# A change to a kernel

A Trainium2 kernel in raw Bass. Each change is traced through the code before it is run; then its result is given, and at the end why.

## The inputs

From the reference program:

~~~python
D_MODEL = 2048
BATCH = 1
SEQ = 256
DEPTH = 2
N_HEADS = 32
HEAD_DIM = 64
SWA_KV_HEADS = 4
SWA_WINDOW = 128
Q_BLOCK = 128
NSA_KV_HEADS = 4
CMP_LEN = 32
CMP_STRIDE = 16
CMP_HIDDEN = 512
SEL_LEN = 64
SEL_TOPK = 16
NSA_WINDOW = 512
D_FF = 5632
CONV_WIDTH = 3
RMS_EPS = 1e-6
MASK_VALUE = -1e30
FORCE_VALUE = 1e30
N_MIXERS = 2
N_SWA_LAYERS = (DEPTH + 1) // 2
N_NSA_LAYERS = DEPTH // 2
SWA_IN = N_HEADS * HEAD_DIM + 2 * SWA_KV_HEADS * HEAD_DIM
NSA_IN = N_HEADS * HEAD_DIM + 6 * NSA_KV_HEADS * HEAD_DIM + 3 * N_HEADS
F32 = jnp.float32
kernel_name = 'hybrid_swa_sink_nsa_convffn'
_drawn_inputs = setup_inputs
def setup_inputs(seed: int = 0) -> dict:
    key = jax.random.key(seed)
    ks = iter(jax.random.split(key, 32))
    def rnd(shape, scale):
        return jax.random.normal(next(ks), shape, jnp.float32) * scale
    HD = N_HEADS * HEAD_DIM
    return {
        'x': rnd((BATCH, SEQ, D_MODEL), 1.0),
        'norm_g': 1.0 + rnd((DEPTH, 4, D_MODEL), 0.02),
        'swa_w_in': rnd((N_SWA_LAYERS, D_MODEL, SWA_IN), D_MODEL ** -0.5),
        'swa_b_in': rnd((N_SWA_LAYERS, SWA_IN), 0.02),
        'swa_sinks': rnd((N_SWA_LAYERS, N_HEADS), 0.5),
        'swa_w_o': rnd((N_SWA_LAYERS, HD, D_MODEL), HD ** -0.5),
        'swa_b_o': rnd((N_SWA_LAYERS, D_MODEL), 0.02),
        'nsa_w_in': rnd((N_NSA_LAYERS, D_MODEL, NSA_IN), D_MODEL ** -0.5),
        'nsa_cmp_pe': rnd((N_NSA_LAYERS, 2, CMP_LEN, HEAD_DIM), 0.1),
        'nsa_cmp_w1': rnd((N_NSA_LAYERS, 2, CMP_LEN * HEAD_DIM, CMP_HIDDEN), (CMP_LEN * HEAD_DIM) ** -0.5),
        'nsa_cmp_b1': rnd((N_NSA_LAYERS, 2, CMP_HIDDEN), 0.02),
        'nsa_cmp_w2': rnd((N_NSA_LAYERS, 2, CMP_HIDDEN, HEAD_DIM), CMP_HIDDEN ** -0.5),
        'nsa_cmp_b2': rnd((N_NSA_LAYERS, 2, HEAD_DIM), 0.02),
        'nsa_w_o': rnd((N_NSA_LAYERS, HD, D_MODEL), HD ** -0.5),
        'ffn_w_gate': rnd((DEPTH, D_MODEL, D_FF), D_MODEL ** -0.5),
        'ffn_w_up': rnd((DEPTH, D_MODEL, D_FF), D_MODEL ** -0.5),
        'ffn_conv_w': rnd((DEPTH, CONV_WIDTH, D_FF), CONV_WIDTH ** -0.5),
        'ffn_conv_b': rnd((DEPTH, D_FF), 0.02),
        'ffn_w_down': rnd((DEPTH, D_FF, D_MODEL), D_FF ** -0.5),
    }
def setup_inputs(seed=0):
    import zlib
    import numpy as np
    out = dict(_drawn_inputs(seed))
    spreads = {}
    factors = {'nsa_cmp_b1': 6.862, 'nsa_cmp_b2': 4.131, 'ffn_conv_b': 3.557}
    for name, (base, spread) in spreads.items():
        noise = np.random.default_rng([zlib.crc32(name.encode()), seed]).standard_normal(out[name].shape)
        drawn = base * np.exp(spread * noise) if base else spread * noise
        out[name] = jnp.asarray(drawn.astype(out[name].dtype))
    for name, factor in factors.items():
        out[name] = (out[name] * factor).astype(out[name].dtype)
    return out
~~~

## The kernel

This version passes the check below. Parts that the changes do not touch are left out, as marked.

~~~python
from contextlib import ExitStack
import numpy as np
import concourse.bass as bass
from concourse import mybir
F32 = mybir.dt.float32
F32R = mybir.dt.float32r
ALU = mybir.AluOpType
ACT = mybir.ActivationFunctionType
P = 128
S = 256
D = 2048
F = 5632
HD = 64
NH = 32
GROUPS = 4
HPG = NH // GROUPS
KT = D // P
FT = F // P
UNIT = 512
UT = UNIT // P
NF = F // UNIT
CK = 2
CW = CK * UNIT
RING = 4
CH = KT // CK
# ... lines 26 to 28 left out
CMP_LEN, CMP_STRIDE = 32, 16
NC = (S - CMP_LEN) // CMP_STRIDE + 1
EPS = 1e-6
FAR = 1e30
NO_KEY = 1e20
CAUSAL = S // 2 * 3
TT = S // P
NP = 16
# ... lines 37 to 42 stand in the diff
LAST_SLOT = 47
PAIR_ORDER = [(0, c) for c in range(6)] + [(1, c) for c in range(6)] + [(0, 6), (0, 7), (1, 6), (1, 7)]
IDLE_PRODUCTS = 11
FIRST_PRODUCTS = (9, 2, 3)
OUT_PARTS = [(0, 2), (2, 4), (4, 6), (6, 7), (7, 8)]
def first_chunk(u):
# ... lines 49 to 59 stand in the diff
        return [(i, "swa") for i in range(HPG)]
    return [(0, "cmp")] + [(2 * p + h, k) for p in range(HPG // 2) for k in ("sel", "win") for h in range(2)]
def attention_pairs(layer):
    if layer == 0:
        return [(2 * n, 2 * n + 1) for n in range(HPG // 2)]
    return [(0,)] + [(2 * n + 1, 2 * n + 2) for n in range(HPG)]
def attention_steps(layer):
# ... lines 67 to 70 left out
    for k in range(2 * (GROUPS * per + LAG + 1)):
        m, h = divmod(k, 2)
        if m < last:
            slot = FIRST_SLOT + k * slots // (2 * per)
        else:
            slot = (GROUPS - 1) * slots + FIRST_SLOT + (k - 2 * last) * (LAST_SLOT - FIRST_SLOT) // final
# ... lines 77 to 79 left out
def build_program(nc, x, gains, stream, b_in, b_o, sinks, conv, pe, b1, w2, b2k, b2v, w_gates, out):
    with ExitStack() as ctx:
        def sb(name, shape, dt=F32, c=ctx):
            return c.enter_context(nc.sbuf_tensor(name, [P] + shape if isinstance(shape, list) else shape, dt))
        def sem(name):
            return ctx.enter_context(nc.semaphore(name))
        sets = [ctx.enter_context(nc.psum_tensor(f"set{i}", [P, UT, 512], F32)) for i in range(2)]
        ps_scores = [sets[1][:, 0, :], sets[1][:, 1, :]]
        ps_turned = sets[1][:, 2, :]
        ps_o = sets[1][:, 3, :]
        norm_banks = [sets[0], sets[1], sets[0], sets[1], sets[1]]
        raw = sb("raw", [RING, CW])
        whi = sb("whi", [RING, CW], F32R)
        wlo = sb("wlo", [RING, CW], F32R)
        x_sb = sb("x_sb", [CH, TT, FC])
        half = sb("half", [2, UT, S])
        ones = sb("ones", [P])
        ident = sb("ident", [P])
        fold = sb("fold", [HD])
        diag = sb("diag", [TT, P])
        rnorm = sb("rnorm", [S])
# ... lines 101 to 113 left out
        b1_sb = sb("b1_sb", [2, UT])
        b2k_sb = sb("b2k_sb", [1])
        b2v_sb = sb("b2v_sb", [HD])
# ... lines 117 to 120 left out
            hs = sb("hs", [KT, 2 * S], F32R, c)
# ... lines 122 to 136 left out
        with ExitStack() as c:
# ... lines 138 to 142 left out
                wg_split = sb("wg_split", [KT, 2, 96], F32R, c2)
# ... lines 144 to 149 left out
                block_f = sb("block_f", [KT, GROUPS * NC], F32, c2)
            with ExitStack() as c2:
                z_sb = sb("z_sb", [UNIT], F32, c2)
            sb("hold_q", [UT * S], F32, c)
            with ExitStack() as c2:
                k_raw = sb("k_raw", [2, 2, S], F32, c2)
                v_raw = sb("v_raw", [2, 2, S], F32, c2)
# ... lines 157 to 160 left out
            v_nat = sb("v_nat", [2, TT, S], F32, c)
            kc_all = sb("kc_all", [GROUPS * 2 * NP], F32, c)
            vc_all = sb("vc_all", [GROUPS * HD], F32, c)
            repeat = sb("repeat", [HPG * NP], F32, c)
            vc_rep = sb("vc_rep", [GROUPS * HD], F32, c)
            own_head = sb("own_head", [HPG], F32, c)
            gates = sb("gates", [TT, 96], F32, c)
            dist = sb("dist", [CAUSAL], F32, c)
            bias = sb("bias", [HPG, CAUSAL], F32, c)
# ... lines 170 to 174 left out
                wg_raw = sb("wg_raw", [KT, 96], F32, c2)
# ... lines 176 to 181 left out
            gate_t = sb("gate_t", [S], F32, c)
            low_c = sb("low_c", [TT, HPG], F32, c)
            sum_c = sb("sum_c", [TT, HPG], F32, c)
            with ExitStack() as c2:
                cmp_h = sb("cmp_h", [2, UT, GROUPS * NC], F32, c2)
                w2k_sb = sb("w2k_sb", [UT, P], F32, c2)
                w2v_sb = sb("w2v_sb", [UT, HD], F32, c2)
# ... lines 189 to 193 left out
        raw_in = [sem(f"raw_in{i}") for i in range(RING)]
        hi_ready, lo_ready, chunk_used = sem("hi_ready"), sem("lo_ready"), sem("chunk_used")
        half_ready, evacuated = sem("half_ready"), sem("evacuated")
        const_in, late_in, filled = sem("const_in"), sem("late_in"), sem("filled")
# ... lines 198 to 202 left out
        rows_made, x_copied, kv_biased = sem("rows_made"), sem("x_copied"), sem("kv_biased")
        prepared = sem("prepared")
        x_half, x_half_turned, h_hi_half, h_half = sem("x_half"), sem("x_half_turned"), sem("h_hi_half"), sem("h_half")
        x_ready, x_turned, h_hi_ready, h_ready = sem("x_ready"), sem("x_turned"), sem("h_hi_ready"), sem("h_ready")
        x_squared, y_squared, total_sq = sem("x_squared"), sem("y_squared"), sem("total_sq")
        root_ready, r_ready, diag_ready = sem("root_ready"), sem("r_ready"), sem("diag_ready")
        r_spread, rnorm_ready = sem("r_spread"), sem("rnorm_ready")
        y_first, y_scaled = sem("y_first"), sem("y_scaled")
        k_dup_ready, v_turned, v_ready = sem("k_dup_ready"), sem("v_turned"), sem("v_ready")
        bias_ready = sem("bias_ready")
        scores_ready, scores_read, exp_ready = sem("scores_ready"), sem("scores_read"), sem("exp_ready")
        total_ready, recip_ready, probs_ready = sem("total_ready"), sem("recip_ready"), sem("probs_ready")
        probs_turned, turned_copied = sem("probs_turned"), sem("turned_copied")
        o_ready, o_hi_ready, o_read = sem("o_ready"), sem("o_hi_ready"), sem("o_read")
# ... lines 217 to 223 stand in the diff
        gate_half, gate_summed, gate_scaled = sem("gate_half"), sem("gate_summed"), sem("gate_scaled")
        gate_turned, q_first = sem("gate_turned"), sem("q_first")
        cmp_probs = sem("cmp_probs")
        vc_rep_done, vc_done = sem("vc_rep_done"), sem("vc_done")
        cmp_made, vc_rep_ready, v_staged, cmp_step = sem("cmp_made"), sem("vc_rep_ready"), sem("v_staged"), sem("cmp_step")
        summed, ffn_scaled = sem("summed"), sem("ffn_scaled")
        passed_dve, passed_pool = sem("passed_dve"), sem("passed_pool")
        out_ready, out_done = sem("out_ready"), sem("out_done")
        N_CONST = 9
        def items_before(layer, g=0):
# ... lines 234 to 254 left out
        def bias_made(layer, g, i, kind):
            if layer == 0:
                return HPG * g + i + 1
            before = bias_before(layer) + (HPG + 1) * g
            if g == 0:
                return before + (HPG + 1 if kind == "cmp" else i + 1)
# ... lines 261 to 269 stand in the diff
        def before_in_set(u):
            for v in range(u - 1, -1, -1):
                if set_of(v) == set_of(u):
                    return v
            return None
        block = ctx.enter_context(nc.Block())
        @block.sync
        def _(sp):
# ... lines 278 to 296 left out
            for dst, src in consts:
                sp.dma_start(dst, src).then_inc(const_in, 16)
            turns = stream.rearrange("(n s) p c -> n s p c", s=RING)
            def fetch_run(lo, hi):
                with sp.Fori(0, (hi - lo) // RING) as n:
                    for s in range(RING):
                        sp.wait_ge(lo_ready, n * RING + (lo - RING + s + 1))
                        sp.dma_start(raw[:, s, :], turns[n + lo // RING, s]).then_inc(raw_in[s], 16)
            def fetch_outputs(o):
                for n, (k, c) in enumerate(PAIR_ORDER):
                    g = first_chunk(o) + n
                    sp.wait_ge(lo_ready, g - RING + 1)
# ... lines 309 to 315 stand in the diff
                sp.wait_ge(out_ready, hi)
                sp.dma_start(out[:, lo * CK:hi * CK], out_f[:, lo * CK:hi * CK]).then_inc(out_done, 16)
            sp.wait_ge(out_done, 16 * len(OUT_PARTS))
        @block.gpsimd
        def _(pool):
            nc.gpsimd.memset(ones[:], 1.0).then_inc(filled, 1)
            nc.gpsimd.memset(eps[:], EPS).then_inc(filled, 1)
            nc.gpsimd.memset(ident[:], 0.0).then_inc(filled, 1)
# ... lines 324 to 435 left out
        def _(pe):
# ... lines 437 to 538 left out
            def h_waits(n):
                def waits(c):
# ... lines 541 to 558 left out
            def warm_up(k):
                for _ in range(FIRST_PRODUCTS[k]):
                    mm(sets[1][:, UT - 1, 0:P], ones[:], ones[:], start=True, stop=True)
            def spread_r(n):
                if n == 0:
                    pe.wait_ge(post_in, 32)
                    nc.tensor.transpose(norm_banks[0][0:5 * KT, UT - 1, S:S + P], post_sb[:].rearrange("p a b -> p (a b)"),
                                        ident[:])
# ... lines 567 to 605 stand in the diff
                items = attention_items(layer)
                q0 = (Q0, Q1)[layer]
                at = attention_steps(layer)[host]
                def scores(m):
                    i, kind = pair_item(layer, m)
                    g = group_pair(layer, m)[0]
# ... lines 612 to 618 stand in the diff
                            pe.wait_ge(evacuated, UT * (q0 + g) + p + 1)
                            for t in range(TT):
                                ins = mm(b[:, t * P + p * 2 * NP:t * P + (p + 1) * 2 * NP], qg[:, p, t * P:(t + 1) * P],
# ... lines 622 to 624 left out
                    if kind == "swa":
                        pe.wait_ge(evacuated, UT * (q0 + g) + i // 2 + 1)
                    which = 1 if kind == "win" else 0
# ... lines 628 to 680 left out
            def turn_values(which, b):
                for tt in range(TT):
                    for f in range(2):
# ... lines 684 to 765 stand in the diff
            for layer in range(2):
                q0, o0, ff, dn = ((Q0, O0, FF0, DN0), (Q1, O1, FF1, DN1))[layer]
                n = 2 * layer
                if layer == 0:
# ... lines 770 to 773 left out
                    warm_up(1)
                    unit(KV0, hs, waits=h_waits(n))
                else:
# ... lines 777 to 788 stand in the diff
                pe.wait_ge(v_ready, 1 if layer == 0 else 3)
                for g in range(GROUPS - 1):
                    q_unit(q0 + 1 + g, tile_before=attention(layer, g))
# ... lines 792 to 829 left out
        def _(act):
            A = nc.scalar.activation
            def split(g0, more=0, turn=0):
                slot = g0 % RING
                act.wait_ge(raw_in[slot], turn + 16 * (g0 // RING + 1))
                if g0 >= RING:
                    act.wait_ge(chunk_used, more + (g0 - RING + 1))
                A(whi[:, slot, :], raw[:, slot, :], ACT.Copy).then_inc(hi_ready, 1)
# ... lines 838 to 853 left out
            def unit(u, evac, lp=None, done=RING, after_split=None, norm_next=False):
                more, turn, _ = loop_terms(lp)
                n = CHF if (DN0 <= u < DN0 + 4 or u >= DN1) else CH
                g0 = first_chunk(u)
                last = u == UNITS - 1
                for c in range(done, n + (0 if last else RING - 1)):
                    split(g0 + c, more, turn)
                    if after_split:
                        after_split(c)
                evac()
                if not norm_next:
                    split(g0 + n + RING - 1, more, turn)
# ... lines 866 to 923 left out
            def after_q0_split(c):
                if c in (RING + 2, RING + 3):
                    bias_kv(c - RING - 2)
# ... lines 927 to 1016 left out
            for layer in range(2):
                q0, o0, ff, dn = ((Q0, O0, FF0, DN0), (Q1, O1, FF1, DN1))[layer]
                if layer == 0:
                    first_norm()
                else:
                    prenorm(2, 4, KC1)
                    def kc_evac():
                        act.dma_start(wg_raw[:], w_gates).then_inc(late_in, 16)
                        act.dma_start(w2k_sb[:, :, 0:HD], w2[:, 0]).then_inc(late_in, 16)
                        act.dma_start(w2k_sb[:, :, HD:P], w2[:, 0]).then_inc(late_in, 16)
# ... lines 1027 to 1060 stand in the diff
                        A(v_nat[:, 0].rearrange("p a b -> p (a b)"), sets[1][:, 0, :], ACT.Copy).then_inc(v_ready, 1)
                        return
                    act.wait_ge(gate_turned, 1)
                    act.wait_ge(kc_done, 1)
                    A(gates[:].rearrange("p a b -> p (a b)"), ps_turned[:, S:S + TT * 96], ACT.Exp,
                      scale=-1.0).then_inc(gate_exp, 1)
                    act.wait_ge(cmp_made, 1)
# ... lines 1068 to 1073 left out
                    act.wait_ge(vc_done, 1)
                    A(vc_all[0:NC, :], ps_o[0:NC, 0:S], ACT.Copy).then_inc(vc_ready, 1)
                def q_bias(u):
                    if layer == 1:
                        return
                    for t in range(UT):
                        act.wait_ge(prepared, 2)
# ... lines 1081 to 1098 stand in the diff
                    attention_unit(q0 + 1 + g, lambda: q_bias(q0 + 1 + g), attention(layer, g))
                n = 2 * layer
                act.wait_ge(chunk_used, first_chunk(o0))
                act.wait_ge(rows_made, 16)
# ... lines 1103 to 1139 left out
        def _(dve):
            V = nc.vector
            def split(g0, more=0):
                slot = g0 % RING
                dve.wait_ge(hi_ready, more + (g0 + 1))
                V.tensor_tensor(wlo[:, slot, :], raw[:, slot, :], whi[:, slot, :].bitcast(F32),
                                ALU.subtract).then_inc(lo_ready, 1)
            def loop_terms(lp):
                return (lp[0] * lp[1], lp[0] * lp[2]) if lp else (0, 0)
            def unit(u, evac, lp=None, done=RING, after_split=None, norm_next=False):
                more, _ = loop_terms(lp)
                n = CHF if (DN0 <= u < DN0 + 4 or u >= DN1) else CH
                g0 = first_chunk(u)
                last = u == UNITS - 1
                for c in range(done, n + (0 if last else RING - 1)):
                    split(g0 + c, more)
                    if after_split:
                        after_split(c)
                evac()
                if not norm_next:
                    split(g0 + n + RING - 1, more)
            def add_halves(u, dst, lp=None, scale=None, width=S):
                _, more_e = loop_terms(lp)
                st = set_of(u)
                for t in range(UT):
                    dve.wait_ge(half_ready, more_e + (halves_before(u) + t + 1))
                    b, h = sets[st][:, t, width:2 * width], half[:, st, t, 0:width]
                    if scale is None:
                        ins = V.tensor_tensor(dst(t), h, b, ALU.add)
                    else:
                        ins = V.scalar_tensor_tensor(dst(t), b, scale, h, ALU.mult, ALU.add)
                    ins.then_inc(evacuated, 1)
# ... lines 1172 to 1233 left out
            def row_of_r(tiles):
                return rnorm[:].unsqueeze(1).to_broadcast([P, tiles, S])
# ... lines 1236 to 1315 left out
            def times_r(u, t, k):
                dve.wait_ge(evacuated, UT * (u + 1))
                V.tensor_tensor(t, t, row_of_r(t.shape[1]), ALU.mult).then_inc(summed, 1)
                dve.wait_ge(summed, k)
# ... lines 1320 to 1407 left out
            def output_pair(u, evacs, step):
                g0 = first_chunk(u)
                for tile in range(len(PAIR_ORDER) * UT):
                    if tile <= LAST_SLOT:
                        step(tile)
                    if tile >= UT and tile % UT == 2:
                        split(g0 + RING + tile // UT - 1)
                        if tile // UT == 14:
# ... lines 1416 to 1423 stand in the diff
                ins.then_inc(k_dup_ready, 1)
            def build_blocks(n):
                for j in range(GROUPS):
                    hp = (j % 2) * HD
                    for par in range(2):
                        a = kc_raw[hp:hp + HD, n, j // 2, par:par + 1]
                        kv = bass.AP(tensor=a.tensor, offset=a.offset, ap=[a.ap[0], [2, KT], [CMP_STRIDE, NC]])
                        emb = pe_sb[hp:hp + HD, n, par:CMP_LEN:2].unsqueeze(2).to_broadcast([HD, KT, NC])
                        ins = V.tensor_tensor(block_f[par * HD:(par + 1) * HD, :, j * NC:(j + 1) * NC], kv, emb, ALU.add)
                ins.then_inc(block_built, 1)
            for layer in range(2):
                q0, o0, ff, dn = ((Q0, O0, FF0, DN0), (Q1, O1, FF1, DN1))[layer]
                if layer == 0:
                    first_norm()
                else:
                    def kc_evac():
                        spread_to_rnorm(2)
                        add_halves(KC1, lambda t: kc_raw[:, t // 2, t % 2, :])
# ... lines 1442 to 1474 stand in the diff
                        if half_unit == 0:
                            dve.wait_ge(q_first, GROUPS * layer + g + 1)
                        else:
                            dve.wait_ge(chunk_used, first_chunk(u) + CH)
                        bank = sets[0][:, 2 * (g % 2) + half_unit, :]
# ... lines 1480 to 1493 stand in the diff
                output_pair(o0, [y_evac(o0 + k, n, k) for k in range(2)], attention(layer, GROUPS - 1))
                for k in range(2, 4):
                    unit(o0 + k, y_evac(o0 + k, n, k), norm_next=k == 3)
                norms(n, o0 + 3, 4 * layer + 2, ff)
                def ffn_pair(ff, lp, f, first=False):
# ... lines 1499 to 1501 left out
                    def evac():
                        if first:
                            spread_to_rnorm(2 * layer + 1)
                            V.memset(gate_in[:, :, 0:2], 0.0).then_inc(cleared, 1)
                            dve.wait_ge(cleared, 1 + layer)
                        add_halves(ff, lambda t: gate_in[:, t, 2:], lp)
# ... lines 1508 to 1556 left out
    for layer in range(2):
# ... lines 1558 to 1564 left out
    stream = np.concatenate([p.reshape(-1, P, CW) for p in parts])
# ... lines 1566 to 1592 left out
~~~

## The check

Each version is built for the chip and then run in the instruction-level simulator with its race detector on. The run must end, and the outputs must be finite and agree with the reference within bounds. A version can fail by a data race, a semaphore race, a deadlock, NaN or inf, wrong values, a read of memory that it has not written, or a refusal by the build. The simulator fills memory that was never written with NaN and refuses most reads of bytes that still belong to an earlier tile.

## Change 1, to the kernel above

~~~diff
--- before.py
+++ after.py
@@ -37,6 +37,10 @@
 KV0, Q0, O0, FF0, DN0 = 0, 1, 5, 9, 31
 KC1, KS1, KW1, WK1, WV1, Q1, O1, FF1, DN1 = 35, 36, 37, 38, 39, 40, 44, 48, 70
 UNITS = 74
+MIXED = [(KS1, c) for c in range(4)] + [(u, c + d) for c in range(4) for u, d in ((KS1, 4), (WK1, 0))]
+MIXED += [(u, c + d) for c in range(4) for u, d in ((KW1, 0), (WK1, 4))]
+MIXED += [v for c in range(4) for v in ((KW1, c + 4), (WV1, 2 * c), (WV1, 2 * c + 1))]
+MIXED += [(Q1, c) for c in range(8)]
 LAG = 2
 TURNED_SUMS = 3
 FIRST_SLOT = 3
@@ -49,11 +53,17 @@
     longer = min(max(u - DN0, 0), 4) + min(max(u - DN1, 0), 4)
     return CH * u + (CHF - CH) * longer
 CHUNKS = first_chunk(UNITS)
+MIXED_AT = first_chunk(KS1)
+def used_up(u, c=CH - 1):
+    return MIXED_AT + MIXED.index((u, c)) + 1
+def freed_by(u, c=CH - 1):
+    return MIXED.index((u, c)) + RING
 def end_of(u):
     return first_chunk(u) + 14 if u in (O0, O1) else first_chunk(u + 1)
 def halves_before(u):
     without = [b for base in (O0, DN0, O1, DN1) for b in range(base, base + 4)]
     without += [b for base in (Q0, Q1) for b in range(base, base + GROUPS)]
+    without += [KS1, KW1, WK1, WV1]
     return UT * sum(v not in without for v in range(u))
 def attention_items(layer):
     if layer == 0:
@@ -217,7 +227,7 @@
         cw_ready, conv_step, gate_ready = sem("cw_ready"), sem("conv_step"), sem("gate_ready")
         hid_f, hid_hi, hid_ready = sem("hid_f"), sem("hid_hi"), sem("hid_ready")
         block_built, block_hi, block_ready = sem("block_built"), sem("block_hi"), sem("block_ready")
-        pads_ready, z_folded = sem("pads_ready"), sem("z_folded")
+        pads_ready, z_ready, z_folded = sem("pads_ready"), sem("z_ready"), sem("z_folded")
         cmp_h_ready, cleared = sem("cmp_h_ready"), sem("cleared")
         wg_hi, wg_ready, kc_done, gate_dot, kc_ready = sem("wg_hi"), sem("wg_ready"), sem("kc_done"), sem("gate_dot"), sem("kc_ready")
         vc_ready, gate_exp, gate_plus, gates_ready = sem("vc_ready"), sem("gate_exp"), sem("gate_plus"), sem("gates_ready")
@@ -261,9 +271,9 @@
             return before + (1 if kind == "cmp" else i + 2)
         PAIRS = [GROUPS * len(attention_pairs(layer)) for layer in range(2)]
         def set_of(u):
-            if u in (KV0, KC1, KW1, WV1):
+            if u in (KV0, KC1):
                 return 1
-            if Q0 <= u <= O0 or Q1 <= u <= O1 or u in (KS1, WK1):
+            if Q0 <= u <= O0 or KS1 <= u <= O1:
                 return 0
             base = next(b for b in (DN1, FF1, O1, DN0, FF0, O0) if u >= b)
             return (u - base) % 2
@@ -309,7 +319,12 @@
                     sp.dma_start(raw[:, g % RING, :], stream[first_chunk(o + k) + c]).then_inc(raw_in[g % RING], 16)
             fetch_run(2 * RING, first_chunk(O0))
             fetch_outputs(O0)
-            fetch_run(first_chunk(O0 + 2), first_chunk(O1))
+            fetch_run(first_chunk(O0 + 2), MIXED_AT)
+            for n, (u, c) in enumerate(MIXED):
+                g = MIXED_AT + n
+                sp.wait_ge(lo_ready, g - RING + 1)
+                sp.dma_start(raw[:, g % RING, :], stream[first_chunk(u) + c]).then_inc(raw_in[g % RING], 16)
+            fetch_run(MIXED_AT + len(MIXED), first_chunk(O1))
             fetch_outputs(O1)
             fetch_run(first_chunk(O1 + 2), CHUNKS)
             for n, (lo, hi) in enumerate(OUT_PARTS):
@@ -567,39 +582,42 @@
                 pe.wait_ge(diag_ready, n + 1)
                 mm(norm_banks[n][:, UT - 1, 0:S], ones[:], diag[:].rearrange("p a b -> p (a b)"), start=True,
                    stop=True).then_inc(r_spread, 1)
+            def q_chunk(u, c, g, banks, tile_before=None):
+                slot = g % RING
+                for j in range(CK):
+                    kt = CK * c + j
+                    r = hs[:, kt, :]
+                    if kt == KT - 1:
+                        turns = [(t, i) for t in range(UT) for i in range(3)]
+                    else:
+                        turns = [(t + a, i) for t in (0, 1) for i in range(3) for a in (0, 2)]
+                    for n, (t, i) in enumerate(turns):
+                        if tile_before and n % 6 == 0:
+                            tile_before(c * UT + j * CK + n // 6)
+                        if kt == 0 and n == 0:
+                            if u in (Q0 + 1, KW1):
+                                pe.wait_ge(rnorm_ready, 1 if u < KW1 else 3)
+                            if u in (Q1, Q1 + 1):
+                                pe.wait_ge(evacuated, UT * ((KS1 if u == Q1 else KW1) + 1))
+                            elif u in (Q0 + 2, Q0 + 3, Q1 + 2, Q1 + 3):
+                                pe.wait_ge(evacuated, UT * (u - 1))
+                        if j == 0 and n == 0:
+                            pe.wait_ge(lo_ready, g + 1)
+                        cols = slice(j * UNIT + t * P, j * UNIT + (t + 1) * P)
+                        w = (wlo if i == 2 else whi)[:, slot, cols]
+                        ins = mm(sets[0][:, banks[t // 2], (t % 2) * S:(t % 2 + 1) * S], w, r[:, S:2 * S] if i == 1 else r[:, 0:S],
+                                 start=kt == 0 and i == 0 and t % 2 == 0, stop=kt == KT - 1 and i == 2 and t % 2 == 1)
+                        if kt == KT - 1 and (t, i) == (1, 2) and u not in (KS1, KW1):
+                            ins.then_inc(q_first, 1)
+                ins.then_inc(chunk_used, 1)
+            def q_banks(u):
+                second = u == KW1 or (u - (Q0 if u < O0 else Q1)) % 2 == 1 and u != KS1
+                return [2, 3] if second else [0, 1]
             def q_unit(u, waits=None, tile_before=None, after_chunk=None):
-                g = (u - Q0) if u < O0 else (u - Q1)
-                banks = [2 * (g % 2), 2 * (g % 2) + 1]
                 for c in range(CH):
                     if waits:
                         waits(c)
-                    slot = (first_chunk(u) + c) % RING
-                    for j in range(CK):
-                        kt = CK * c + j
-                        r = hs[:, kt, :]
-                        if kt == KT - 1:
-                            turns = [(t, i) for t in range(UT) for i in range(3)]
-                        else:
-                            turns = [(t + a, i) for t in (0, 1) for i in range(3) for a in (0, 2)]
-                        for n, (t, i) in enumerate(turns):
-                            if tile_before and n % 6 == 0:
-                                tile_before(c * UT + j * CK + n // 6)
-                            if kt == 0 and n == 0:
-                                if u == Q0 + 1:
-                                    pe.wait_ge(rnorm_ready, 1)
-                                if g >= 2:
-                                    pe.wait_ge(evacuated, UT * (u - 1))
-                                elif u == Q1:
-                                    pe.wait_ge(evacuated, UT * (WK1 + 1))
-                            if j == 0 and n == 0:
-                                pe.wait_ge(lo_ready, first_chunk(u) + c + 1)
-                            cols = slice(j * UNIT + t * P, j * UNIT + (t + 1) * P)
-                            w = (wlo if i == 2 else whi)[:, slot, cols]
-                            ins = mm(sets[0][:, banks[t // 2], (t % 2) * S:(t % 2 + 1) * S], w, r[:, S:2 * S] if i == 1 else r[:, 0:S],
-                                     start=kt == 0 and i == 0 and t % 2 == 0, stop=kt == KT - 1 and i == 2 and t % 2 == 1)
-                            if kt == KT - 1 and (t, i) == (1, 2):
-                                ins.then_inc(q_first, 1)
-                    ins.then_inc(chunk_used, 1)
+                    q_chunk(u, c, first_chunk(u) + c, q_banks(u), tile_before)
                     if after_chunk:
                         after_chunk(c)
             def attention(layer, host):
@@ -612,7 +630,7 @@
                     if m >= 1:
                         pe.wait_ge(scores_read, item(layer, m, 0))
                     if m == 0:
-                        pe.wait_ge(k_dup_ready, 1 if layer == 0 else 3)
+                        pe.wait_ge(k_dup_ready, 1 if layer == 0 else 5)
                     if kind == "cmp":
                         b = ps_scores[0]
                         for p in range(HPG // 2):
@@ -684,82 +702,89 @@
                         ins = nc.tensor.transpose(sets[1][:, b, tt * S + f * P:tt * S + (f + 1) * P],
                                                   v_raw[:, which, f, tt * P:(tt + 1) * P], ident[:])
                 ins.then_inc(v_turned, 1)
-            def compress_unit(u, n, after_chunk):
-                st = set_of(u)
-                pe.wait_ge(block_ready, n + 1)
-                pe.wait_ge(pads_ready, n + 1)
-                pe.wait_ge(evacuated, UT * (before_in_set(u) + 1))
-                for c in range(CH):
-                    g = first_chunk(u) + c
-                    pe.wait_ge(lo_ready, g + 1)
-                    for j in range(CK):
-                        kt = CK * c + j
-                        both = blocks[n][:, kt].rearrange("p a b -> p (a b)")
-                        cols = slice(j * UNIT, (j + 1) * UNIT)
-                        mm(sets[st][:, 0, :], both, whi[:, g % RING, cols], start=kt == 0, stop=False)
-                        ins = mm(sets[st][:, 0, :], both, wlo[:, g % RING, cols], start=False, stop=kt == KT - 1)
-                    ins.then_inc(chunk_used, 1)
-                    after_chunk(c)
-            def fold_halves(u):
-                st = set_of(u)
-                pe.wait_ge(half_ready, halves_before(u + 1))
+            def compress_chunk(u, c, g):
+                n = u - WK1
+                if c == 0:
+                    pe.wait_ge(block_ready, n + 1)
+                    pe.wait_ge(pads_ready, n + 1)
+                    pe.wait_ge(evacuated, UT * (KC1 + 1))
+                pe.wait_ge(lo_ready, g + 1)
+                for j in range(CK):
+                    kt = CK * c + j
+                    both = blocks[n][:, kt].rearrange("p a b -> p (a b)")
+                    cols = slice(j * UNIT, (j + 1) * UNIT)
+                    mm(sets[1][:, 3 * n, :], both, whi[:, g % RING, cols], start=kt == 0, stop=False)
+                    ins = mm(sets[1][:, 3 * n, :], both, wlo[:, g % RING, cols], start=False, stop=kt == KT - 1)
+                ins.then_inc(chunk_used, 1)
+            def fold_halves(n):
+                pe.wait_ge(z_ready, n + 1)
                 for t in range(UT):
-                    ins = mm(sets[st][:, 2, t * HD:t * HD + GROUPS * NC], z_sb[:, t * P:(t + 1) * P],
+                    at_t = n * S + t * HD
+                    ins = mm(sets[1][:, 2, at_t:at_t + GROUPS * NC], z_sb[:, t * P:(t + 1) * P],
                              fold[:, 0:GROUPS * NC], start=True, stop=True)
                 ins.then_inc(z_folded, 1)
-            def after_wk(c):
-                o = sets[set_of(WK1)][0:96, 1, :]
+            def gate_products(c):
+                o = sets[1][0:96, 1, :]
                 if c == 0:
                     pe.wait_ge(wg_ready, 1)
+                    pe.wait_ge(evacuated, UT * (KC1 + 1))
                 for kt in (CK * c, CK * c + 1):
                     mm(o, wg_split[:, kt, 0, :], hs[:, kt, :], start=kt == 0, stop=False)
                     ins = mm(o[:, S:2 * S], wg_split[:, kt, 1, :], hs[:, kt, 0:S], start=False, stop=kt == KT - 1)
                 if c == CH - 1:
                     ins.then_inc(gate_dot, 1)
-            def after_wv(c):
-                if c == 0:
-                    fold_halves(WK1)
-                if c == 2:
-                    pe.wait_ge(summed, 7)
-                    turn_values(0, 1)
-                    turn_values(1, 3)
-            def after_q0(layer):
-                def after(c):
-                    if layer == 1 and c == CH - 1:
-                        pe.wait_ge(vc_ready, 1)
-                        pe.wait_ge(cmp_made, 1)
-                        pe.wait_ge(v_ready, 2)
-                        mm(sets[1][:, 0, 0:GROUPS * HD], repeat[0:NC, :], vc_all[0:NC, :],
-                           start=True, stop=True).then_inc(vc_rep_done, 1)
-                    if layer == 1 and c == 0:
-                        fold_halves(WV1)
-                    if layer == 0 and c == 1:
-                        spread_r(0)
-                    if c != 5:
-                        return
-                    if layer == 0:
-                        pe.wait_ge(kv_biased, 4)
-                        turn_values(0, 0)
-                        return
-                    pe.wait_ge(evacuated, UT * (WV1 + 1))
-                    pe.wait_ge(v_ready, 3)
-                    pe.wait_ge(late_in, 16 * 4)
-                    pe.wait_ge(gate_scaled, 1)
-                    for tt in range(TT):
-                        ins = nc.tensor.transpose(ps_turned[:, S + tt * 96:S + (tt + 1) * 96],
-                                                  gate_t[0:96, tt * P:(tt + 1) * P], ident[0:96, 0:96])
-                    ins.then_inc(gate_turned, 1)
+            def compressed_keys_and_values():
+                pe.wait_ge(cmp_h_ready, 1)
+                pe.wait_ge(late_in, 16 * 4)
+                pe.wait_ge(gate_scaled, 1)
+                for tt in range(TT):
+                    ins = nc.tensor.transpose(ps_turned[:, S + tt * 96:S + (tt + 1) * 96],
+                                              gate_t[0:96, tt * P:(tt + 1) * P], ident[0:96, 0:96])
+                ins.then_inc(gate_turned, 1)
+                for t in range(UT):
+                    ins = mm(ps_turned[:, 0:GROUPS * NC], w2k_sb[:, t, :], cmp_h[:, 0, t, :],
+                             start=t == 0, stop=t == UT - 1)
+                ins.then_inc(kc_done, 1)
+                for g in range(GROUPS):
+                    o = ps_o[0:NC, g * HD:(g + 1) * HD]
                     for t in range(UT):
-                        ins = mm(ps_turned[:, 0:GROUPS * NC], w2k_sb[:, t, :], cmp_h[:, 0, t, :],
-                                 start=t == 0, stop=t == UT - 1)
-                    ins.then_inc(kc_done, 1)
-                    for g in range(GROUPS):
-                        o = ps_o[0:NC, g * HD:(g + 1) * HD]
-                        for t in range(UT):
-                            mm(o, cmp_h[:, 1, t, g * NC:(g + 1) * NC], w2v_sb[:, t, :], start=t == 0, stop=False)
-                        ins = mm(o, ones[0:1, 0:NC], b2v_sb[0:1, :], start=False, stop=True)
-                    ins.then_inc(vc_done, 1)
-                return after
+                        mm(o, cmp_h[:, 1, t, g * NC:(g + 1) * NC], w2v_sb[:, t, :], start=t == 0, stop=False)
+                    ins = mm(o, ones[0:1, 0:NC], b2v_sb[0:1, :], start=False, stop=True)
+                ins.then_inc(vc_done, 1)
+            def repeat_values():
+                pe.wait_ge(vc_ready, 1)
+                pe.wait_ge(cmp_made, 1)
+                pe.wait_ge(v_ready, 3)
+                mm(sets[1][:, 0, 0:GROUPS * HD], repeat[0:NC, :], vc_all[0:NC, :], start=True,
+                   stop=True).then_inc(vc_rep_done, 1)
+            def mixed_units():
+                for n, (u, c) in enumerate(MIXED):
+                    g = MIXED_AT + n
+                    if u in (WK1, WV1):
+                        compress_chunk(u, c, g)
+                    else:
+                        q_chunk(u, c, g, q_banks(u))
+                    if u == KW1:
+                        gate_products(c)
+                    if (u, c) == (KW1, 5):
+                        fold_halves(0)
+                    if (u, c) == (Q1, 1):
+                        fold_halves(1)
+                    if (u, c) == (Q1, 3):
+                        pe.wait_ge(summed, 5)
+                        pe.wait_ge(gate_summed, 1)
+                        turn_values(0, 1)
+                        turn_values(1, 0)
+                    if (u, c) == (Q1, 4):
+                        compressed_keys_and_values()
+                    if (u, c) == (Q1, 6):
+                        repeat_values()
+            def after_q0(c):
+                if c == 1:
+                    spread_r(0)
+                if c == 5:
+                    pe.wait_ge(kv_biased, 4)
+                    turn_values(0, 0)
             def copied_waits(c):
                 if c == 0:
                     pe.wait_ge(x_copied, CH)
@@ -777,12 +802,10 @@
                     turn_x(n, 0)
                     unit(KC1, hs, waits=h_waits(n), tile_before=mid_chunk(n))
                     spread_r(n)
-                    unit(KS1, hs, spread=n)
-                    unit(KW1, hs)
-                    compress_unit(WK1, 0, after_wk)
-                    compress_unit(WV1, 1, after_wv)
-                q_unit(q0, waits=copied_waits if layer == 0 else None, after_chunk=after_q0(layer))
-                if layer == 1:
+                if layer == 0:
+                    q_unit(q0, waits=copied_waits, after_chunk=after_q0)
+                else:
+                    mixed_units()
                     pe.wait_ge(kc_ready, 1)
                     pe.wait_ge(vc_rep_ready, 1)
                     pe.wait_ge(gate_exp, 1)
@@ -1027,34 +1050,34 @@
                         act.dma_start(w2v_sb[:], w2[:, 1]).then_inc(late_in, 16)
                         unit_first_half(KC1)
                     unit(KC1, kc_evac, done=CH)
-                    for n, u in enumerate((KS1, KW1)):
-                        unit(u, lambda u=u: unit_first_half(u))
-                        act.wait_ge(block_built, n + 1)
-                        A(blocks[n][:, :, 0, 0:GROUPS * NC], block_f[:], ACT.Copy).then_inc(block_hi, 1)
-                        if n == 0:
-                            act.wait_ge(late_in, 64)
-                            A(wg_split[:, :, 0, :], wg_raw[:], ACT.Copy).then_inc(wg_hi, 1)
-                    for n, u in enumerate((WK1, WV1)):
-                        def evac(u=u, n=n):
-                            st = set_of(u)
-                            act.wait_ge(chunk_used, first_chunk(u) + CH)
-                            if n == 0:
-                                act.wait_ge(block_ready, 2)
-                            A(z_sb[:], sets[st][:, 0, :], ACT.Copy).then_inc(half_ready, UT)
-                            if n == 0:
-                                act.wait_ge(gate_dot, 1)
-                                A(gate_t[0:96, :], sets[st][0:96, 1, 0:S], ACT.Copy).then_inc(gate_half, 1)
-                            else:
-                                for w in range(2):
-                                    act.wait_ge(v_turned, 2 + w)
-                                    A(v_nat[:, w].rearrange("p a b -> p (a b)"), sets[1][:, 1 + 2 * w, :],
-                                      ACT.Copy).then_inc(v_ready, 1)
-                            act.wait_ge(z_folded, n + 1)
-                            for t in range(UT):
-                                ins = A(cmp_h[:, n, t, :], sets[st][:, 2, t * HD:t * HD + GROUPS * NC],
-                                        ACT.Gelu_apprx_tanh, bias=b1_sb[:, n, t:t + 1])
-                            ins.then_inc(cmp_h_ready, 1)
-                        unit(u, evac)
+                def block_high(n):
+                    act.wait_ge(block_built, n + 1)
+                    A(blocks[n][:, :, 0, 0:GROUPS * NC], block_f[:], ACT.Copy).then_inc(block_hi, 1)
+                def gate_weights_high():
+                    act.wait_ge(late_in, 64)
+                    A(wg_split[:, :, 0, :], wg_raw[:], ACT.Copy).then_inc(wg_hi, 1)
+                def copy_z(n):
+                    act.wait_ge(chunk_used, used_up(WK1 + n))
+                    if n == 0:
+                        act.wait_ge(block_ready, 2)
+                    else:
+                        act.wait_ge(z_folded, 1)
+                    A(z_sb[:], sets[1][:, 3 * n, :], ACT.Copy).then_inc(z_ready, 1)
+                def copy_gates():
+                    act.wait_ge(gate_dot, 1)
+                    A(gate_t[0:96, :], sets[1][0:96, 1, 0:S], ACT.Copy).then_inc(gate_half, 1)
+                def hidden_units():
+                    act.wait_ge(z_folded, 2)
+                    for n in range(2):
+                        for t in range(UT):
+                            at_t = n * S + t * HD
+                            ins = A(cmp_h[:, n, t, :], sets[1][:, 2, at_t:at_t + GROUPS * NC],
+                                    ACT.Gelu_apprx_tanh, bias=b1_sb[:, n, t:t + 1])
+                    ins.then_inc(cmp_h_ready, 1)
+                def copy_values():
+                    for w in range(2):
+                        act.wait_ge(v_turned, 2 + w)
+                        A(v_nat[:, w].rearrange("p a b -> p (a b)"), sets[1][:, 1 - w, :], ACT.Copy).then_inc(v_ready, 1)
                 def after_values():
                     if layer == 0:
                         act.wait_ge(v_turned, 1)
@@ -1081,18 +1104,40 @@
                         act.wait_ge(q_scaled, UT * (u - Q0) + t + 1)
                         A(qg[:, t, :], qg[:, t, :], ACT.Identity,
                           bias=b_q[:, UT * (u - Q0) + t:UT * (u - Q0) + t + 1]).then_inc(evacuated, 1)
-                def q0_evac():
-                    q_bias(q0)
-                    if layer == 1:
-                        act.wait_ge(vc_rep_done, 1)
-                        A(vc_rep[:], sets[1][:, 0, 0:GROUPS * HD], ACT.Copy).then_inc(vc_rep_ready, 1)
+                def copy_repeated():
+                    act.wait_ge(vc_rep_done, 1)
+                    A(vc_rep[:], sets[1][:, 0, 0:GROUPS * HD], ACT.Copy).then_inc(vc_rep_ready, 1)
                 def after_split(c):
-                    if layer == 0:
-                        after_q0_split(c)
+                    after_q0_split(c)
                     if c == RING + 5:
                         after_values()
-                unit(q0, q0_evac, after_split=after_split)
-                if layer == 0:
+                def mixed_splits():
+                    for n in range(RING, len(MIXED) + RING):
+                        split(MIXED_AT + n)
+                        if n == 4:
+                            block_high(0)
+                        if n == 5:
+                            gate_weights_high()
+                        if n == 9:
+                            block_high(1)
+                        if n == freed_by(WK1):
+                            copy_z(0)
+                        if n == freed_by(KW1):
+                            copy_gates()
+                        if n == freed_by(WV1):
+                            copy_z(1)
+                        if n == freed_by(Q1, 1):
+                            hidden_units()
+                        if n == freed_by(Q1, 3):
+                            copy_values()
+                        if n == freed_by(Q1, 4):
+                            after_values()
+                        if n == freed_by(Q1, 6):
+                            copy_repeated()
+                if layer == 1:
+                    mixed_splits()
+                else:
+                    unit(q0, lambda: q_bias(q0), after_split=after_split)
                     act.wait_ge(rows_turned, 1)
                     act.dma_start(rows.rearrange("n (k f) -> (n k) f", f=P), post_rows[0:5 * KT, :]).then_inc(rows_made, 16)
                 for g in range(GROUPS - 1):
@@ -1416,8 +1461,8 @@
                             evacs[0]()
                 evacs[1]()
                 split(g0 + 2 * CH + RING - 1)
-            def duplicate(which):
-                for j in range(GROUPS):
+            def duplicate(which, half_of=None):
+                for j in range(GROUPS) if half_of is None else (2 * half_of, 2 * half_of + 1):
                     src = k_raw[(j % 2) * HD:(j % 2) * HD + HD, which, j // 2, :]
                     for h in range(2):
                         ins = V.tensor_copy(k_dup[h * HD:(h + 1) * HD, which, j, :], src)
@@ -1442,33 +1487,31 @@
                     unit(KC1, kc_evac, done=CH)
                     times_r(KC1, kc_raw[:].rearrange("p a b s -> p (a b) s"), 3)
                     build_blocks(0)
-                    for n, u in enumerate((KS1, KW1)):
-                        unit(u, lambda: add_halves(u, lambda t: (k_raw if t < 2 else v_raw)[:, n, t % 2, :]))
-                        times_r(u, k_raw[:, n], 2 * n + 4)
-                        times_r(u, v_raw[:, n], 2 * n + 5)
-                        duplicate(n)
-                        dve.wait_ge(block_hi, n + 1)
-                        V.tensor_tensor(blocks[n][:, :, 1, 0:GROUPS * NC], block_f[:],
-                                        blocks[n][:, :, 0, 0:GROUPS * NC].bitcast(F32), ALU.subtract).then_inc(block_ready, 1)
-                        if n == 0:
-                            dve.wait_ge(block_ready, 1)
-                            build_blocks(1)
-                            dve.wait_ge(wg_hi, 1)
-                            V.tensor_tensor(wg_split[:, :, 1, :], wg_raw[:], wg_split[:, :, 0, :].bitcast(F32),
-                                            ALU.subtract).then_inc(wg_ready, 1)
-                    for n, u in enumerate((WK1, WV1)):
-                        def evac():
-                            if n == 0:
-                                dve.wait_ge(gate_half, 1)
-                                V.tensor_tensor(gate_t[0:96, :], gate_t[0:96, :], sets[set_of(u)][0:96, 1, S:2 * S],
-                                                ALU.add).then_inc(gate_summed, 1)
-                                dve.wait_ge(gate_summed, 1)
-                                V.tensor_tensor(gate_t[0:96, :], gate_t[0:96, :], rnorm[0:96, :],
-                                                ALU.mult).then_inc(gate_scaled, 1)
-                                dve.wait_ge(gate_scaled, 1)
-                            dve.wait_ge(cmp_h_ready, n + 1)
-                            dve.sem_inc(evacuated, UT)
-                        unit(u, evac)
+                def block_low(n):
+                    dve.wait_ge(block_hi, n + 1)
+                    V.tensor_tensor(blocks[n][:, :, 1, 0:GROUPS * NC], block_f[:],
+                                    blocks[n][:, :, 0, 0:GROUPS * NC].bitcast(F32), ALU.subtract).then_inc(block_ready, 1)
+                def gate_weights_low():
+                    dve.wait_ge(wg_hi, 1)
+                    V.tensor_tensor(wg_split[:, :, 1, :], wg_raw[:], wg_split[:, :, 0, :].bitcast(F32),
+                                    ALU.subtract).then_inc(wg_ready, 1)
+                def read_kv(n):
+                    dve.wait_ge(chunk_used, used_up((KS1, KW1)[n]))
+                    for k, t in enumerate((k_raw, v_raw)):
+                        V.tensor_tensor(t[:, n], sets[0][:, 2 * n + k, :].rearrange("p (f s) -> p f s", f=2), row_of_r(2),
+                                        ALU.mult).then_inc(evacuated, 2)
+                    dve.wait_ge(evacuated, UT * ((KS1, KW1)[n] + 1))
+                    dve.sem_inc(summed, 1)
+                def sum_gates():
+                    dve.wait_ge(gate_half, 1)
+                    V.tensor_tensor(gate_t[0:96, :], gate_t[0:96, :], sets[1][0:96, 1, S:2 * S], ALU.add).then_inc(gate_summed, 1)
+                    dve.wait_ge(gate_summed, 1)
+                    V.tensor_tensor(gate_t[0:96, :], gate_t[0:96, :], rnorm[0:96, :], ALU.mult).then_inc(gate_scaled, 1)
+                def invert_gates():
+                    dve.wait_ge(gate_exp, 1)
+                    V.tensor_scalar(gates[:], gates[:], 1.0, None, ALU.add).then_inc(gate_plus, 1)
+                    dve.wait_ge(gate_plus, 1)
+                    V.reciprocal(gates[:], gates[:]).then_inc(gates_ready, 1)
                 def q_evac(u):
                     g = u - q0
                     for half_unit in range(2):
@@ -1480,14 +1523,36 @@
                         V.scalar_tensor_tensor(qg[:, 2 * half_unit:2 * half_unit + 2, :],
                                                bank.rearrange("p (t s) -> p t s", t=2), -HD ** -0.5, row_of_r(2),
                                                ALU.mult, ALU.mult).then_inc(evacuated if layer == 1 else q_scaled, 2)
-                def q0_evac():
-                    if layer == 1:
-                        dve.wait_ge(gate_exp, 1)
-                        V.tensor_scalar(gates[:], gates[:], 1.0, None, ALU.add).then_inc(gate_plus, 1)
-                        dve.wait_ge(gate_plus, 1)
-                        V.reciprocal(gates[:], gates[:]).then_inc(gates_ready, 1)
-                    q_evac(q0)
-                unit(q0, q0_evac, after_split=after_q0_split if layer == 0 else None)
+                def mixed_splits():
+                    for n in range(RING, len(MIXED) + RING):
+                        if n == len(MIXED) + RING - 1:
+                            q_evac(q0)
+                        split(MIXED_AT + n)
+                        if n == 4:
+                            block_low(0)
+                        if n == 6:
+                            gate_weights_low()
+                        if n == 8:
+                            build_blocks(1)
+                        if n == 10:
+                            block_low(1)
+                        if n == freed_by(KS1):
+                            read_kv(0)
+                        if n in (freed_by(KS1) + 1, freed_by(KS1) + 2):
+                            duplicate(0, n - freed_by(KS1) - 1)
+                        if n == freed_by(KW1):
+                            read_kv(1)
+                            dve.sem_inc(evacuated, 2 * UT)
+                        if n == freed_by(KW1) + 1:
+                            sum_gates()
+                        if n in (freed_by(KW1) + 2, freed_by(KW1) + 3):
+                            duplicate(1, n - freed_by(KW1) - 2)
+                        if n == freed_by(Q1, 6):
+                            invert_gates()
+                if layer == 1:
+                    mixed_splits()
+                else:
+                    unit(q0, lambda: q_evac(q0), after_split=after_q0_split)
                 for g in range(GROUPS - 1):
                     attention_unit(q0 + 1 + g, lambda: q_evac(q0 + 1 + g), attention(layer, g))
                 n = 2 * layer
~~~

### Trace

1. Inventory of the hunks.
 - `MIXED` interleaves KS1, WK1, KW1, WV1 and Q1 chunks. `used_up` and `freed_by` are new, and `halves_before` drops four units.
 - Semaphore `z_ready` is added.
 - `set_of` puts KS1..O1 in set 0.
 - SP fetches follow `MIXED`.
 - PE: `q_chunk` also serves KS1 and KW1. `k_dup_ready` 3 becomes 5. Compress goes to `sets[1]` banks 0 and 3, gates to bank 1, folds to bank 2.
 - ACT: the unit loops become `mixed_splits`.
 - DVE: the same, with `read_kv`, `duplicate` in halves, and two `sem_inc` calls.

2. Order. n 0-3 is KS1 0-3. n 4-11 alternates KS1 4-7 with WK1 0-3. n 12-19 alternates KW1 0-3 with WK1 4-7. n 20-31 is KW1 4-7 (at 20, 23, 26, 29) with WV1 pairs, 31 being WV1,7. n 32-39 is Q1. That makes 40 chunks, five units of 8, so `first_chunk(Q1)+CH` is still MIXED_AT+40. The `freed_by` values are KS1 14, WK1 23, KW1 33, WV1 35, Q1,1 37, Q1,3 39, Q1,4 40, Q1,6 42.

3. Does the stream stay aligned? Each g is fetched once into slot g % 4 behind `lo_ready >= g-3`, and ACT's split waits for `raw_in` and for chunk g-4. `fetch_run` needs multiples of 4. The old single run already began at `first_chunk(O0+2)` and used `lo // RING`, but CHF's definition is left out. With 22 chunks per DN unit, MIXED_AT is 344, and 384 and 408 divide too.

4. First trips. ACT n=4 runs split, then `block_high(0)`, behind `block_built` 1. DVE n=4 runs `block_low(0)`. PE chunk 5 waits for `block_ready` 1. ACT n=5 and DVE n=6 split the gate weights, needed after chunk 12. DVE n=8 runs `build_blocks(1)` and ACT n=9 waits for `block_built` 2. DVE split 9 needs only ACT split 9, issued before `block_high(1)`. DVE n=10 gives `block_ready` 2, needed at chunk 21. No cycle here.

5. The removed line `dve.wait_ge(block_ready, 1)` stood before `build_blocks(1)`. Could the write of `block_f` pass the read in `block_low(0)`? Both are on DVE. The Trainium skill's Vector engine page calls that queue strict FIFO and describes a drain between operations; its stale-data warning concerns a read after a write. This is a write after a read, now with four splits and a gate operation between. ACT's own read is behind `block_hi` 1. The order rests on the queue alone, and a detector demanding a semaphore could object. This remains a small risk.

6. PSUM for KS1. `q_chunk` gives KS1 no `evacuated` wait. The last unit to target banks 0 and 1 of set 0 was DN0+2, and KC1's set-1 predecessor DN0+3 implies `evacuated` 140, above the 136 needed; the `turn_x(2, c)` transposes written there afterwards are read before the `h_ready` counts that `h_waits(2)` waits for. `spread_r(2)` uses set 0 bank 3, which KS1 avoids. KW1 takes banks 2 and 3 behind `rnorm_ready` 3, closing that.

7. DVE n=14: `read_kv(0)` waits for MIXED_AT+11, chunk 10. It reads banks 0 and 1 with one PSUM operand each, and `evacuated` goes 144 to 148, matching UT*37. `row_of_r(2)` matches the [P,2,256] shape. Q1's first product waits for 148. `read_kv(1)` waits for chunk 29, reads banks 2 and 3, and reaches 152; `sem_inc` makes 160. Q1+1 waits for 152, and Q1+2 waits for 164, Q1's evacuation. The sequencer increments follow a wait on the completed operations, so they announce nothing early.

8. Is the accumulation right? The first t=0 product clears the bank and t=1 overwrites where bits are clear; then all three terms add. `r[:, S:2*S]` is the low part of hs. Compress, gate and fold products use other banks, so no start flag clears another open group. Gates start once over 512 columns and then add on the right half.

9. Set 1. Bank 0 and gate bank 1 first wait for `evacuated` 144. WV1 in bank 3 follows in PE order. ACT n=23 copies bank 0 to `z_sb` after chunk 19; PE folds after chunk 23 on `z_ready` 1. Could `z_sb` overlap `wg_split`, whose products now last until chunk 29? `z_sb` is 2048 bytes at a stack base; a `wg_split` row of one kt is 768 bytes, so any overlap from the front reaches kt 0-2. Those products follow chunks 12 and 14, before chunk 19 completes.

10. PE after chunk 33 waits for `z_ready` 2. ACT gives it at n=35, needing chunk 31 and `z_folded` 1. ACT n=33 needs `gate_dot`, issued after chunk 29. DVE n=34 needs `gate_half`. None needs chunk 34. `hidden_units` at n=37 waits for `z_folded` 2. Fold columns end at 256+192+60=508, inside the bank.

11. After chunk 35, PE waits for `summed` 5 (3 plus two) and `gate_summed`, then turns values into banks 1 and 0. Bank 1's readers are done by `gate_summed`; bank 0's by `z_ready` 1. ACT n=39 copies bank 1-w on `v_turned` 2 and 3. After chunk 36, `cmp_h_ready` 1 guards bank 2, and bank 3 was freed by `z_ready` 2. ACT n=40 supplies `vc_ready`; PE after chunk 38 waits for it plus `v_ready` 3 before rewriting bank 0. ACT n=42 copies it; DVE n=42 needs `gate_exp` from n=40.

12. Last trip. DVE n=43 runs `q_evac(q0)` before split 43: `q_first` 5 (KS1 and KW1 are excluded) and chunk 39, which needs no DVE split after 39. `z_sb`'s last read precedes `q_first` in PE order. `k_dup_ready` is 1+4=5.

13. Shared bytes. `duplicate(1)` reads `k_raw` at n=35 and 36, while ACT may write `v_nat` on `v_turned`, which covers only split 35. Whether `v_nat` lies on `k_raw` depends on left-out lines 157-160. Pool's waits are likewise left out. `half_ready` loses UT per compress unit and `halves_before` excludes them.

14. Weighing. No printed line gives a cycle, a wrong count or an unordered bank. The riskiest new access is the reuse of set 1 bank 0 for turned values, closed by `pe.wait_ge(z_ready, n + 1)`. Remaining doubt is a data race through hidden overlays or the dropped DVE wait. The forecast is a pass.

Verdict before the run: it passes the check (chance of passing: 71 in 100).

### Result

The version failed with a data race.

~~~text
RaceCondition: Single-core race (core 0)
WRITE(block_f) without proper synchronization with prior op READ(block_f) which is DVE instruction #952, but this WRITE is only synchronized with DVE instructions through #951.
Prior Instruction I-13116 : DVE TensorTensor wait:S[block_hi]>=1 out=[dt.float32r@blocks0_set+64:[[2048, 128], [128, 16], [1, 60]]] in=[dt.float32@block_f_set:[[960, 128], [1, 960]], dt.float32@blocks0_set:[[2048, 128], [128, 16], [1, 60]]] op=AluOpType.subtract  update:S[block_ready]++1
Current Instruction I-13127 : DVE TensorTensor out=[dt.float32@block_f_set:[[960, 64], [60, 16], [1, 15]]] in=[dt.float32@kc_raw_set+512:[[1024, 64], [2, 16], [16, 15]], dt.float32@pe_sb_set+32:[[64, 64], [2, 16], [0, 15]]] op=AluOpType.add 
~~~

## Trying a fix

Step 5 already found this fault and judged it a small risk. The read in #952, in `block_low(0)`, raises `block_ready`; the write in `build_blocks(1)` is ordered only through #951. The removed `dve.wait_ge(block_ready, 1)` has to stand before that write again.

~~~diff
--- before.py
+++ after.py
@@ -1534,4 +1534,5 @@
                             gate_weights_low()
                         if n == 8:
+                            dve.wait_ge(block_ready, 1)
                             build_blocks(1)
                         if n == 10:
~~~

The wait counts the increment of the very subtraction that reads `block_f`, so every write of `build_blocks(1)` comes after it. That increment was issued four trips earlier on the same engine, so no cycle can form, and no count changes. The remaining risk is a second race that this one hid: `duplicate(1, 1)` reads `k_raw` at n=36 with nothing printed ordering the `v_nat` copy behind it, which matters only if left-out lines make the two share bytes. Chance of passing: 72 in 100.

The patched version passed the check.

The run confirms that the check raises nothing further once the wait stands before `build_blocks(1)`; the patched version was not run on a chip. The patch cures the reported fault and keeps the interleaving. It gives up the freedom to start that write before #952 has completed. The same wait could stand anywhere between `block_low(0)` and the write, for instance at n == 6. The doubt about `v_nat` and `k_raw` brought no report.

## Why change 1 failed

The message reflects the rule: a DVE write needs a semaphore path, or an explicit drain, after an earlier DVE read of the same bytes, and queue order does not count. Before the change the wait on DVE's own increment supplied that path.

On a chip only the checker likely objects (not run). The Trainium skill's PSUM page calls the VectorE queue strict FIFO, and the hazard is a write after a read.

The trace in hindsight. Step 5 found the pair and then left it as "a small risk" because "the order rests on the queue alone", without tracing the remaining waits. DVE split 8 waits for ACT split 8, which waits for `chunk_used` MIXED_AT+5. That chunk, (KS1, 4), waited only for DVE split 4, which runs just before `block_low(0)`. Chunk 5 is the first to wait for `block_ready` 1, and it reaches DVE only through split 9. The wait `dve.wait_ge(gate_summed, 1)` in `sum_gates`, on DVE's own increment before `gate_t` is read and rewritten, was a printed hint that the kernel does not rest on queue order there.

Step 5 credited the strict FIFO statement to the Vector engine page; the PSUM and TensorE pages make it. Step 14 then named the bank 0 reuse as the riskiest access, although that reuse had a wait that closed it and the `block_f` rewrite had none. Step 9's overlap of `z_sb` and `wg_split` assumes a common base that the printed lines do not establish. Step 13's doubts brought no report in the patched version's simulator run.

To carry over. When a reordering drops a wait before a buffer is rewritten, an engine's wait on its own increment included, trace the remaining waits back to the exact instruction that last read it. For two accesses on DVE, a chain that ends one instruction earlier, with no explicit drain between, is a reported race, even with several operations between.
